# A change to a kernel

A Trainium2 kernel in Tile. Each change is traced through the code before it is run; then its result is given, and at the end why.

## The inputs

From the reference program:

~~~python
D_MODEL = 1024
BATCH = 1
SEQ = 512
DEPTH = 2
CHUNK = 64
Q_BLOCK = 128
MEM_LEN = 256
MLA_HEADS = 8
QK_NOPE_DIM = 64
QK_ROPE_DIM = 32
V_HEAD_DIM = 64
Q_LORA_RANK = 256
KV_LORA_RANK = 256
MLA_WIDTH = MLA_HEADS * V_HEAD_DIM
CONV_WIDTH = D_MODEL - MLA_WIDTH
CONV_TAPS = 31
IN_COLS = Q_LORA_RANK + KV_LORA_RANK + QK_ROPE_DIM + 2 * CONV_WIDTH
XA_HEADS = 4
XA_HEAD_DIM = D_MODEL // XA_HEADS
FFN_HIDDEN = ((8 * D_MODEL + 3 * 256 - 1) // (3 * 256)) * 256
ALPHA = (2.0 * DEPTH) ** 0.25
BETA = (8.0 * DEPTH) ** -0.25
ROPE_BASE = 10000.0
LN_EPS = 1e-5
RMS_EPS = 1e-6
kernel_name = "hybrid_mla_conformer_deepnorm_encoder"
~~~

The reference program's inputs, by name, type and shape:

~~~text
x: float32 [1, 512, 1024]
mem: float32 [1, 256, 1024]
positions: int32 [1, 512]
mix_w_in: float32 [2, 1024, 1568]
mix_b_in: float32 [2, 1568]
mla_q_norm: float32 [2, 256]
mla_w_uq: float32 [2, 256, 768]
mla_kv_norm: float32 [2, 256]
mla_w_ukv: float32 [2, 256, 1024]
conv_dw_w: float32 [2, 31, 512]
conv_dw_b: float32 [2, 512]
conv_norm_g: float32 [2, 512]
conv_norm_b: float32 [2, 512]
mix_w_o: float32 [2, 1024, 1024]
ln1_g: float32 [2, 1024]
ln1_b: float32 [2, 1024]
xa_w_q: float32 [2, 1024, 1024]
xa_w_kv: float32 [2, 1024, 2048]
xa_w_o: float32 [2, 1024, 1024]
ln2_g: float32 [2, 1024]
ln2_b: float32 [2, 1024]
ffn_w_in: float32 [2, 1024, 5632]
ffn_w_down: float32 [2, 2816, 1024]
ln3_g: float32 [2, 1024]
ln3_b: float32 [2, 1024]
~~~

## The kernel

This version passes the check below. Parts that the changes do not touch are left out, as marked.

~~~python
from contextlib import ExitStack, contextmanager
import concourse.bass as bass
import concourse.tile as tile
from concourse import mybir
from concourse._compat import with_exitstack
from concourse.masks import make_identity
F32 = mybir.dt.float32
F32R = mybir.dt.float32r
I32 = mybir.dt.int32
AF = mybir.ActivationFunctionType
ALU = mybir.AluOpType
AX = mybir.AxisListType
PSUM = bass.MemoryType.PSUM
DRAM = bass.MemoryType.DRAM
P = 128
D = 1024
SEQ = 512
DEPTH = 2
NT = SEQ // P
KD = D // P
MEM = 256
HEADS = 8
NOPE, ROPE, VD = 64, 32, 64
QR, KVR = 256, 256
CW = 512
TAPS = 31
CIN = QR + KVR + ROPE
XH = 4
FFN = 2816
NJ = FFN // P
ALPHA = (2.0 * DEPTH) ** 0.25
LN_EPS = 1e-5
RMS_EPS = 1e-6
MLA_SCALE = (NOPE + ROPE) ** -0.5
XA_SCALE = (D // XH) ** -0.5
NEG = -float(2.0 ** 100)
RESIDENT = 4
RING = 7
RAW = 3
BIG = 26
SCRATCH = 9
POOL_TILES = (1,)
PS_TILES = (1,)
OUT_ORDER = (0, 1, 4, 5, 6, 7, 2, 3)
ITEMS = 3
ET = mybir.EngineType
ORDERED = (ET.PE, ET.DVE, ET.Activation, ET.Pool, ET.SP)
INV_FREQ = [
# ... lines 49 to 53 left out
TURN_BITS = 0x28BE60DB9391054A7F09
TURN_PARTS = [((TURN_BITS >> (80 - 12 * (i + 1))) & 0xFFF) * 2.0 ** (-12 * (i + 1)) for i in range(6)]
TWO_PI = 6.283185307179586
class Event:
    time = None
class Weave:
    HOP = 0.15
    SLACK = 0.05
    def __init__(self, **slots):
        self.clock = dict.fromkeys(("PE", "DVE", "ACT", "POOL", "DMA"), 0.0)
        self.slots = {k: [0.0] * n for k, n in slots.items()}
        self.streams = []
    def add(self, rank, gen):
        s = {"rank": rank, "gen": gen, "ready": 0.0, "last": None, "req": None}
        s["req"] = next(gen, None)
        if s["req"] is not None:
            self.streams.append(s)
    def start(self, s):
        eng, _, get, _, wait, _, _, _ = s["req"]
        t = max(s["ready"] + (0.0 if eng == s["last"] else self.HOP), self.clock[eng])
        for e in wait:
            if e.time is None:
                return None
            t = max(t, e.time)
        for k in set(get):
            if len(self.slots[k]) < get.count(k):
                return None
            t = max(t, sorted(self.slots[k])[get.count(k) - 1])
        return t
    def run(self):
        while self.streams:
# ... lines 85 to 95 left out
            t, _, s = min(picks, key=lambda x: x[0])
            eng, cost, get, put, wait, fire, lag, _ = s["req"]
            for k in get:
                self.slots[k].remove(min(self.slots[k]))
# ... lines 100 to 108 left out
            if s["req"] is None:
                self.streams.remove(s)
def step(eng, cost, get=(), put=(), wait=(), fire=None, lag=0.0, rank=None):
    return eng, cost, get, put, wait, fire, lag, rank
def pe(n, width, m=P, **kw):
    return step("PE", n * max(width * 0.4219, 0.833 * m) * 1e-3, **kw)
def dve(width, n=1, fixed=70, **kw):
    return step("DVE", n * (width * 1.0417 + fixed) * 1e-3, **kw)
def act(width, n=1, fixed=150, **kw):
    return step("ACT", n * (width * 0.833 + fixed) * 1e-3, **kw)
def pool(cost, **kw):
    return step("POOL", cost, **kw)
def dma(kib, **kw):
    return step("DMA", max(0.5, kib * 0.0031), lag=1.7, **kw)
@contextmanager
def issue_order(tc, engines):
# ... lines 125 to 130 left out
    for i in traced[start:]:
        if i.engine in engines:
            if i.engine in prev:
                tc.add_manual_dep(i, prev[i.engine].name,
# ... lines 135 to 138 left out
def encoder(ctx: ExitStack, tc: tile.TileContext, x_in, mem_in, pos_in, wu, wc, wuq, wukv, wo,
            xq, xk, xv, xo, fin, fdn, vec, row, out):
    nc = tc.nc
    const = ctx.enter_context(tc.tile_pool(name="const", bufs=1))
    rawp = ctx.enter_context(tc.tile_pool(name="rawp", bufs=RAW))
    wring = ctx.enter_context(tc.tile_pool(name="wring", bufs=RING))
    big = ctx.enter_context(tc.tile_pool(name="big", bufs=BIG))
    s2 = ctx.enter_context(tc.tile_pool(name="s2", bufs=SCRATCH))
    small = ctx.enter_context(tc.tile_pool(name="small", bufs=6))
    vecp = ctx.enter_context(tc.tile_pool(name="vecp", bufs=1))
    stg = ctx.enter_context(tc.tile_pool(name="stg", bufs=1))
    acc = ctx.enter_context(tc.tile_pool(name="acc", bufs=4, space=PSUM))
    ps = ctx.enter_context(tc.tile_pool(name="ps", bufs=3, space=PSUM))
    cv = ctx.enter_context(tc.tile_pool(name="cv", bufs=1, space=PSUM))
    dram = ctx.enter_context(tc.tile_pool(name="dram", bufs=1, space=DRAM))
    ALL = slice(None)
    def accb():
        return acc.tile([P, 512], F32, name="accb", tag="accb")
    turns = {"n": 0, "of": 4}
    def psb():
        turns["n"] += 1
        if turns["of"] > 1 and turns["n"] % turns["of"] == 0:
            return convb()
        return ps.tile([P, 512], F32, name="psb", tag="psb")
    def convb():
        return cv.tile([P, 512], F32, name="convb", tag="convb")
    def bigt(shape, dt=F32R, name="bigt"):
        return big.tile(shape, dt, name=name, tag="big")
    def pair_tile(name):
        t = bigt([P, 2, SEQ], name=name)
        return t[:, 0], t[:, 1]
    def scr(dt=F32, name="scr"):
        return s2.tile([P, 544], dt, name=name, tag="s2")
    def sm(n, name="sm"):
        return small.tile([P, n], F32, name=name, tag=f"sm{n}")
    def split(src, hi, lo, scale=None):
        if scale is None:
            nc.scalar.copy(hi, src)
            nc.vector.tensor_tensor(lo, src, hi.bitcast(F32), op=ALU.subtract)
        else:
            nc.scalar.activation(hi, src, AF.Copy if isinstance(scale, float) else AF.Identity, scale=scale)
            nc.vector.scalar_tensor_tensor(out=lo, in0=src, scalar=scale, in1=hi.bitcast(F32),
                                           op0=ALU.mult, op1=ALU.subtract)
    def split_steps(src, hi, lo, scale=None, get=(), put=(), fire=None, rank=None):
        n = 1
        for d in src.shape[1:]:
            n *= d
        yield act(n, fixed=60 if scale is None else 150, get=get, rank=rank)
        if scale is None:
            nc.scalar.copy(hi, src)
        else:
            nc.scalar.activation(hi, src, AF.Copy if isinstance(scale, float) else AF.Identity, scale=scale)
        yield dve(n, put=put, fire=fire, rank=rank)
        if scale is None:
            nc.vector.tensor_tensor(lo, src, hi.bitcast(F32), op=ALU.subtract)
        else:
            nc.vector.scalar_tensor_tensor(out=lo, in0=src, scalar=scale, in1=hi.bitcast(F32),
                                           op0=ALU.mult, op1=ALU.subtract)
    def mm3(o, l, r, first, last):
        nc.tensor.matmul(o, l[0], r[0], start=first, stop=False)
        nc.tensor.matmul(o, l[0], r[1], start=False, stop=False)
        nc.tensor.matmul(o, l[1], r[0], start=False, stop=last)
    def cut(pair, *idx):
        return pair[0][idx], pair[1][idx]
    def view(pair, pattern, **kw):
        return pair[0].rearrange(pattern, **kw), pair[1].rearrange(pattern, **kw)
    def blk(i, n=P):
        return slice(i * n, (i + 1) * n)
    def fetch(src, n=1024, pieces=1):
        raw = rawp.tile([P, 1088], F32, name="raw")
        for i in range(pieces):
            nc.sync.dma_start(out=raw[:, blk(i, n // pieces)], in_=src[:, blk(i, n // pieces)])
        return raw
    def weights(src, n=1024, pooled=False, raw=None, pieces=1):
        raw = fetch(src, n) if raw is None else raw
        hi = wring.tile([P, 1088], F32R, name="whi")
        lo = wring.tile([P, 1088], F32R, name="wlo")
        for i in range(pieces):
            sl = blk(i, n // pieces)
            if pooled:
                nc.scalar.copy(hi[:, sl], raw[:, sl])
                nc.gpsimd.tensor_tensor(lo[:, sl], raw[:, sl], hi[:, sl].bitcast(F32), op=ALU.subtract)
            else:
                split(raw[:, sl], hi[:, sl], lo[:, sl])
        return hi[:, :n], lo[:, :n]
    def added_weights(src):
        raw = fetch(src)
        hi = wring.tile([P, 1088], F32R, name="whi")
        lo = wring.tile([P, 1088], F32R, name="wlo")
        nc.scalar.copy(hi[:, :1024], raw[:, :1024])
        nc.scalar.activation(lo[:, :1024], hi[:, :1024].bitcast(F32), AF.Copy, scale=-1.0)
        nc.gpsimd.dma_start(out=lo[:, :1024], in_=src, accum_op=ALU.add)
        return hi[:, :1024], lo[:, :1024]
    class Unit:
        def __init__(self, src, n=1024, gain=None, vector=False):
            self.src, self.n, self.gain, self.vector = src, n, gain, vector or gain is not None
            self.fetched, self.ready = Event(), Event()
            self.raw, self.w = None, None
    def fetching(units):
        for u in units:
            yield dma(u.n // 2, get=("raw",), fire=u.fetched)
            u.raw = fetch(u.src, u.n)
    def splitting(units):
        for u in units:
            yield act(u.n, fixed=80 if u.gain is None else 150, get=("ring",), wait=(u.fetched,))
            raw = u.raw[:, :u.n]
            hi = wring.tile([P, 1088], F32R, name="whi")[:, :u.n]
            lo = wring.tile([P, 1088], F32R, name="wlo")[:, :u.n]
# ... lines 247 to 259 left out
    def moving(src, c=512):
        return view(weights(src, 2 * c), "p (k c) -> p k c", c=c)
    ident = const.tile([P, P], F32, name="ident")
    make_identity(nc, ident)
    mhalf = const.tile([P, 2], F32, name="mhalf")
    nc.vector.memset(mhalf, -0.5)
    maskp = const.tile([P, NT, 2 * ROPE], F32, name="maskp")
    kx = const.tile([P, NT, P], F32, name="kx")
# ... lines 268 to 274 left out
    cosT = const.tile([P, NT, 16], F32, name="cosT")
    sinT = const.tile([P, NT, 16], F32, name="sinT")
    def rope_tables():
        posi = const.tile([P, NT], I32, name="posi")
        nc.gpsimd.dma_start(out=posi, in_=pos_in)
        posf = const.tile([P, NT], F32, name="posf")
# ... lines 281 to 283 left out
        def t64():
            return work[:, next(used), :]
# ... lines 286 to 290 left out
        ah = small.tile([P, 64], F32R, name="ah", bufs=1)
# ... lines 292 to 296 left out
        def whole(dst, src):
            nc.vector.tensor_copy(n, src)
            nc.vector.tensor_copy(m, n)
            nc.vector.tensor_tensor(dst, src, m, op=ALU.subtract)
        tiny = t64()
        nc.vector.tensor_scalar(tiny, ahf, TURN_PARTS[5], None, op0=ALU.mult)
        for src, i in ((al, 4), (ahf, 4), (al, 3), (al, 2), (ahf, 3)):
# ... lines 304 to 306 left out
        for first, (src, i) in enumerate(((ahf, 0), (al, 0), (ahf, 1), (al, 1), (ahf, 2))):
# ... lines 308 to 330 left out
    def load_x(src, tiles=range(NT), pieces=1):
        x = []
        for t in tiles:
            xt = bigt([P, D], F32, name="x")
            for i in range(pieces):
                nc.sync.dma_start(out=xt[:, blk(i, D // pieces)], in_=src[blk(t), blk(i, D // pieces)])
            x.append(xt)
        return x
    def new_xT():
        return [(bigt([P, 2, SEQ], name="xTh"), bigt([P, 2, SEQ], name="xTl")) for _ in range(KD // 2)]
    def xk_of(xT, k):
        return xT[k // 2][0][:, k % 2, :], xT[k // 2][1][:, k % 2, :]
    def transpose_x(xt, t, xT):
        for half in range(2):
            pt = psb()
            for k in range(4):
                nc.tensor.transpose(pt[:, blk(k)], xt[:, blk(half * 4 + k)], ident)
            pv = pt.rearrange("p (a k c) -> p a k c", k=2, c=P)
            for a in range(2):
                nc.scalar.copy(xT[half * 2 + a][0][:, :, blk(t)], pv[:, a])
            for a in range(2):
                hi, lo = xT[half * 2 + a]
                nc.vector.tensor_tensor(lo[:, :, blk(t)], pv[:, a], hi[:, :, blk(t)].bitcast(F32), op=ALU.subtract)
    def load_gb(l, i):
        gb = []
        for j in range(2):
            g = bigt([P, D], F32, name="gb")
            nc.gpsimd.dma_start(out=g, in_=row[l, 2 * i + j:2 * i + j + 1, :].partition_broadcast(P))
            gb.append(g)
        return gb
    def rsqrt(src, eps, scale=None):
        n = src.shape[-1]
        v = sm(n, "ve")
        if scale is None:
            nc.gpsimd.tensor_scalar(v, src, eps, None, op0=ALU.add)
        else:
            nc.gpsimd.tensor_scalar(v, src, scale, eps, op0=ALU.mult, op1=ALU.add)
        r = sm(n, "rstd")
        nc.gpsimd.tensor_tensor(r, v, mhalf[:, 0:n], op=ALU.pow)
        return r
    class Norm:
        def __init__(self, xt, gb):
            self.x, self.gb = xt, gb
            self.st = small.tile([P, 2, 6], F32, name="st", tag="st")
        def half(self, i, y):
            z = self.x[:, blk(i, 512)]
            nc.vector.scalar_tensor_tensor(out=z, in0=z, scalar=ALPHA, in1=y, op0=ALU.mult, op1=ALU.add)
            nc.vector.bn_stats(self.st[:, i, :], z)
        def finish(self, keep=None, pieces=1):
            mv = sm(2, "mv")
            nc.vector.bn_aggr(mv, self.st)
            rstd = rsqrt(mv[:, 1:2], LN_EPS)
            for i in range(pieces):
                x, g, b = (v[:, blk(i, D // pieces)] for v in (self.x, *self.gb))
                nc.vector.scalar_tensor_tensor(out=x, in0=x, scalar=mv[:, 0:1], in1=g,
                                               op0=ALU.subtract, op1=ALU.mult)
                nc.vector.scalar_tensor_tensor(out=x, in0=x, scalar=rstd, in1=b, op0=ALU.mult, op1=ALU.add)
                if keep is not None:
                    keep(x, blk(i, D // pieces))
    class Block:
        def __init__(self, src, pooled=False, added=False):
            self.src, self.pooled, self.added, self.w, self.o = src, pooled, added, None, None
            self.raw, self.pieces = None, 1
        def fetch(self, pieces=1):
            self.pieces, self.raw = pieces, fetch(self.src, pieces=pieces)
        def load(self):
            if self.w is None and self.added:
                self.w = view(added_weights(self.src), "p (k c) -> p k c", c=P)
            elif self.w is None:
                self.w = view(weights(self.src, pooled=self.pooled, raw=self.raw, pieces=self.pieces),
                              "p (k c) -> p k c", c=P)
            return self
        def part(self, xT, sl):
            self.load()
            if self.o is None:
                self.o = accb()
            for k in range(KD):
                mm3(self.o[:, sl], cut(self.w, ALL, k, ALL), cut(xk_of(xT, k), ALL, sl), k == 0, k == KD - 1)
        def first(self, xT):
            self.part(xT, slice(0, 256))
        def done(self, xT):
            self.part(xT, slice(0 if self.o is None else 256, 512))
            return self.o
# ... lines 414 to 435 left out
    mkv = [dram.tile([XH, P, 1024], F32, name=f"mkv{l}") for l in range(DEPTH)]
    def memory_kv(l, wk, wv, begin, stored):
        memT = []
        for m in range(2):
            yield dma(512, get=("big",) * (5 if m == 0 else 1), wait=(begin,), rank=-3)
            if m == 0:
                memT.extend((bigt([P, 4, MEM], name="mTh"), bigt([P, 4, MEM], name="mTl")) for _ in range(2))
            raw = bigt([P, D], F32, name="mem")
            nc.sync.dma_start(out=raw, in_=mem_in[blk(m), :])
            for half in range(2):
                yield pe(4, P, get=("ps",), rank=-3)
                pt = psb()
                for k in range(4):
                    nc.tensor.transpose(pt[:, blk(k)], raw[:, blk(half * 4 + k)], ident)
                hi, lo = memT[half]
                yield from split_steps(pt.rearrange("p (k c) -> p k c", c=P), hi[:, :, blk(m)], lo[:, :, blk(m)],
                                       put=("ps", "big") if half else ("ps",), rank=-3)
        def mk(k, sl=ALL):
            return cut(memT[k // 4], ALL, k % 4, sl)
        for h in range(XH):
            for d in range(2):
                unit = wk[2 * h + d]
                yield pe(24, MEM, wait=(unit.ready,), get=() if d else ("fill",), put=("ring",))
                w = view(unit.w, "p (k c) -> p k c", c=P)
                if d == 0:
                    o = accb()
                for k in range(KD):
                    mm3(o[:, blk(d, MEM)], cut(w, ALL, k, ALL), mk(k), k == 0, k == KD - 1)
            yield act(512, fixed=60, put=("fill",), rank=65)
            st = stg.tile([P, 512], F32, name="st")
            nc.scalar.copy(st, o)
            nc.sync.dma_start(out=mkv[l][h, :, 0:512], in_=st)
        for h in range(XH):
            for m in range(2):
                yield pe(24, MEM, wait=(wv[2 * h].ready, wv[2 * h + 1].ready), get=() if m else ("fill",),
                         put=("ring", "ring") if m else ())
                w = [view(wv[2 * h + u].w, "p (k c) -> p k c", c=MEM) for u in range(2)]
                if m == 0:
                    o = accb()
                for k in range(KD):
                    mm3(o[:, blk(m, MEM)], mk(k, blk(m)), cut(w[k // 4], ALL, k % 4, ALL), k == 0, k == KD - 1)
            last = h == XH - 1
            yield act(512, fixed=60, put=("fill",) + ("big",) * 4 * last, rank=65, fire=stored if last else None)
            st = stg.tile([P, 512], F32, name="st")
            nc.scalar.copy(st, o)
            nc.sync.dma_start(out=mkv[l][h, :, 512:1024], in_=st)
    def mixer_blocks(l):
        return [Block(wu[l, (m % 2) * 4 + m // 2], m >= 3) for m in range(8)]
    def mixer(l, xT, blocks, x_src):
        v = vecp.tile([P, 148], F32, name="vec")
        nc.gpsimd.dma_start(out=v, in_=vec[l])
        hv = vecp.tile([P, 136], F32, name="hvec")
# ... lines 488 to 494 left out
        summed = [ch[m // 2][:, m % 2, :] if m not in POOL_TILES else vecp.tile([P, SEQ], F32, name=f"cs{m}")
                  for m in range(4)]
        def tap(m, d):
            j = m * TAPS + TAPS - 1 - d
            return taps[:, j:j + 1]
        def conv_pool(m):
            src, o = ch[m // 2][:, m % 2, :], summed[m]
            yield act(SEQ, wait=(gated[m],), rank=20)
            nc.scalar.activation(o, src, AF.Identity, scale=tap(m, 0), bias=dw_b[:, m:m + 1])
            for d in range(1, TAPS):
                yield act(SEQ - d, get=("scr",))
                part = scr()[:, :SEQ - d]
                nc.scalar.activation(part, src[:, :SEQ - d], AF.Identity, scale=tap(m, d))
                yield pool((SEQ - d) * 2.1e-3 + 0.14, lag=0.1, put=("scr",), fire=conved[m] if d == TAPS - 1 else None)
                nc.gpsimd.tensor_tensor(o[:, d:], o[:, d:], part, op=ALU.add)
        def convolution(m):
            src, bank = ch[m // 2][:, m % 2, :], "ps" if m in PS_TILES else "cv"
            yield act(SEQ, wait=(gated[m],), get=(bank,), rank=20)
            o = psb() if m in PS_TILES else convb()
            nc.scalar.activation(o, src, AF.Identity, scale=tap(m, 0), bias=dw_b[:, m:m + 1])
            for d in range(1, TAPS):
                yield dve(SEQ - d, fixed=130, lag=1.0 if d == TAPS - 1 else 0.13)
                nc.vector.scalar_tensor_tensor(out=o[:, d:], in0=src[:, :SEQ - d], scalar=tap(m, d),
                                               in1=o[:, d:], op0=ALU.mult, op1=ALU.add)
            yield act(SEQ, fixed=60, put=(bank,), rank=20, fire=conved[m])
            nc.scalar.copy(summed[m], o)
        def block_steps(b, unit):
# ... lines 522 to 526 left out
            for part in range(2):
                yield pe(3 * KD // 2, 512, wait=() if unit is None else (unit.ready,),
                         get=(("acc",) + (("gate",) if b % 2 == 0 else ())) if part == 0 else ())
                if part == 0:
# ... lines 531 to 535 left out
        def gates():
            for m in range(4):
                yield from block_steps(2 * m, u_u.get(2 * m))
                yield act(512, get=("scr", "scr"), put=("ring", "acc"))
                a1s.append(scr()[:, :512])
                nc.scalar.activation(a1s[m], blocks[2 * m].o, AF.Identity, bias=b_a[:, m:m + 1])
                yield from block_steps(2 * m + 1, u_u.get(2 * m + 1))
                yield step("PE", 0.0, fire=gate_made[m])
        def gated_steps(m):
            yield act(512, wait=(gate_made[m],), put=("ring", "fill" if m == 3 else "acc"))
            th = scr()[:, :512]
            nc.scalar.activation(th, blocks[2 * m + 1].o, AF.Tanh, scale=0.5, bias=b_g2[:, m:m + 1])
            yield dve(512, put=("scr", "scr", "gate"), fire=gated[m])
            nc.vector.scalar_tensor_tensor(out=ch[m // 2][:, m % 2, :], in0=th, scalar=1.0, in1=a1s[m],
                                           op0=ALU.add, op1=ALU.mult)
        turns["of"] = 1
        a1s, gate_made = [], [Event() for _ in range(4)]
        begun = sum(b.o is not None for b in blocks)
        loaded = sum(b.w is not None for b in blocks)
        wv = Weave(acc=4 - begun, fill=0, ps=3, cv=1, big=BIG - 10, raw=RAW, ring=RING - loaded, scr=SCRATCH - 1,
                   q=2, gate=2)
        def series(src, n, length=1024, gains=None, vector=False):
            return [Unit(src[u], length, None if gains is None else gains[:, u:u + 1], vector) for u in range(n)]
        u_u = {b: Unit(blocks[b].src) for b in range(8) if blocks[b].w is None}
        wc_u, wkv, wq = series(wc[l], 4, 2 * CIN), series(wukv[l], 2, gains=kn), series(wuq[l], 2, 768, qn)
# ... lines 561 to 566 left out
        cT, c_ready = [], [[Event() for _ in range(NT)] for _ in range(2)]
        roped = [Event() for _ in range(NT)]
        def latent(t):
            o = []
            for half in range(2):
                cs = blk(half, 272)
                for k2 in range(4):
                    put = ("ring", "big", "big") if t == NT - 1 and half else ()
                    get = (("ps",), ("ps", "scr"))[half] if k2 == 0 else ()
                    yield pe(6, 272, wait=(wc_u[k2].ready,), get=get, put=put)
                    if k2 == 0:
                        o.append(psb())
# ... lines 579 to 599 left out
            ra = small.tile([P, 2, 16], F32, name="ra", bufs=2)
            rb = small.tile([P, 2, 16], F32, name="rb", bufs=2)
            nc.gpsimd.tensor_tensor(ra, kr, cosT[:, t:t + 1, :].broadcast_to([P, 2, 16]), op=ALU.mult)
            nc.gpsimd.tensor_tensor(rb, kr, sinT[:, t:t + 1, :].broadcast_to([P, 2, 16]), op=ALU.mult)
            for o in (32, 64):
                nc.gpsimd.tensor_tensor(kx[:, t, o:o + 16], ra[:, 0], rb[:, 1], op=ALU.subtract)
                nc.gpsimd.tensor_tensor(kx[:, t, o + 16:o + 32], ra[:, 1], rb[:, 0], op=ALU.add)
            yield pe(4, P, get=("ps",) + (("big",) * 4 if t == 0 else ()), put=("scr",))
            pt = psb()
            for i in range(4):
                nc.tensor.transpose(pt[:, blk(i)], c[:, blk(i)], ident)
            if not cT:
                cT.extend((bigt([P, 2, SEQ], name="cTh"), bigt([P, 2, SEQ], name="cTl")) for _ in range(2))
            pv = pt.rearrange("p (a k c) -> p a k c", k=2, c=P)
            for a in (1, 0):
                yield from split_steps(pv[:, a], cT[a][0][:, :, blk(t)], cT[a][1][:, :, blk(t)],
                                       put=() if a else ("ps",), fire=c_ready[a][t])
        for t in range(NT):
            wv.add(t, latent(t))
        kxT_box, kx_ready = [], Event()
        def key_rotary():
            yield pe(4, P, wait=roped, get=("ps", "big"))
            kxp = psb()
            for t in range(NT):
                nc.tensor.transpose(kxp[:, blk(t)], kx[:, t, :], ident)
            kxT = bigt([P, 2, SEQ], name="kxT")
            kxT_box.append(kxT)
            yield from split_steps(kxp, kxT[:, 0], kxT[:, 1], put=("ps",), fire=kx_ready)
        wv.add(4.5, key_rotary())
        kts, k_ready = {}, [[Event(), Event()] for _ in range(4)]
        q_ready = [[Event() for _ in range(NT)] for _ in range(4)]
        pair_done = [Event() for _ in range(4)]
        def keys(pair):
            before = (pair_done[pair - 2],) if pair >= 2 else ()
            yield dma(512, wait=(kx_ready,) + before, get=("big", "big"))
            tiles = [bigt([P, 2, SEQ], name="kt") for _ in range(2)]
            for par in range(2):
                oth = blk(1 - par, 64)
                nc.sync.dma_start(out=tiles[par][oth, :, :].bitcast(F32), in_=kxT_box[0][oth, :, :].bitcast(F32))
            yield pe(6, SEQ, wait=(wkv[0].ready, wkv[1].ready, *c_ready[1]), get=("acc",),
                     put=("ring", "ring") if pair == 3 else ())
            o = accb()
            for k in range(2):
                mm3(o, cut(wkv[k].w, ALL, blk(pair)), cut(cT[1], ALL, k, ALL), k == 0, k == 1)
            kts[pair] = [(kt[:, 0, :], kt[:, 1, :]) for kt in tiles]
            for par, kt in enumerate(tiles):
                own = blk(par, 64)
                yield from split_steps(o[own, :], kt[own, 0, :], kt[own, 1, :], put=("acc",) if par else (),
                                       fire=k_ready[pair][par])
        qTs = {}
        def queries(pair, t):
            before = (pair_done[pair - 2],) if pair >= 2 else ()
            yield pe(6, 192, wait=(wq[0].ready, wq[1].ready, c_ready[0][t]) + before,
                     get=("acc", "scr", "q") + (("big", "big") if t == 0 else ()),
                     put=("ring", "ring") if pair == 3 and t == 3 else ())
            if pair not in qTs:
                qTs[pair] = (bigt([P, 2, SEQ], name="qTh"), bigt([P, 2, SEQ], name="qTl"))
            qT = qTs[pair]
            o = accb()
            for k in range(2):
                mm3(o[:, :192], cut(cT[0], ALL, k, blk(t)), cut(wq[k].w, ALL, blk(pair, 192)), k == 0, k == 1)
            qs = scr(name="qs")
            nc.gpsimd.tensor_copy(qs[:, 96:160], maskp[:, t, :])
            yield act(64, 3, fixed=70)
            nc.scalar.copy(qs[:, 0:64], o[:, 0:64])
            nc.scalar.copy(qs[:, 192:256], o[:, 96:160])
            nc.scalar.copy(qs[:, 256:320].rearrange("p (h c) -> p h c", c=32),
                           o[:, :192].rearrange("p (h c) -> p h c", c=96)[:, :, 64:96])
            yield pool(1.3)
            oh = qs[:, 256:320].rearrange("p (h c) -> p h c", c=32)
            ra = small.tile([P, 2, 32], F32, name="qra", bufs=2)
            rb = small.tile([P, 2, 32], F32, name="qrb", bufs=2)
            for tab, dst in ((cosT, ra), (sinT, rb)):
                for hf in range(2):
                    nc.gpsimd.tensor_tensor(dst[:, :, blk(hf, 16)], oh[:, :, blk(hf, 16)],
                                            tab[:, t:t + 1, :].broadcast_to([P, 2, 16]), op=ALU.mult)
            dst = qs[:, 64:256].rearrange("p (a c) -> p a c", a=2)
            nc.gpsimd.tensor_tensor(dst[:, :, 0:16], ra[:, :, 0:16], rb[:, :, 16:32], op=ALU.subtract)
            nc.gpsimd.tensor_tensor(dst[:, :, 16:32], ra[:, :, 16:32], rb[:, :, 0:16], op=ALU.add)
            yield pe(2, P)
            for h in range(2):
                nc.tensor.transpose(o[:, 256 + h * P:256 + (h + 1) * P], qs[:, blk(h)], ident)
            yield from split_steps(o[:, 256:512].rearrange("p (h c) -> p h c", c=P), qT[0][:, :, blk(t)],
                                   qT[1][:, :, blk(t)], MLA_SCALE, put=("acc", "scr", "q"), fire=q_ready[pair][t])
        vt, v_ready = [None] * NT, [Event() for _ in range(NT)]
        def values(t):
            yield pe(6, SEQ, wait=(wkv[0].ready, wkv[1].ready, c_ready[1][t]), get=("acc", "big"))
            o = accb()
            for k in range(2):
                mm3(o, cut(cT[1], ALL, k, blk(t)), cut(wkv[k].w, ALL, slice(512, 1024)), k == 0, k == 1)
            vt[t] = pair_tile("vv")
            yield from split_steps(o, vt[t][0], vt[t][1], put=("acc",), fire=v_ready[t])
        items = [(pair, t, hs) for pair in range(4)
                 for t, hs in ((0, (0, 1)), (1, (0, 1)), (2, (0,)), (2, (1,)), (3, (0,)), (3, (1,)))]
        ya, outs = [None] * 4, [None] * 4
        mixed = [Event() for _ in items]
        def item_steps(n_item, pair, t, hs):
            nk = (t + 1) * P
            n = len(hs)
            before = ()
            if n_item >= ITEMS:
                before = (mixed[n_item - ITEMS],)
            yield pe(3 * n, nk, wait=(q_ready[pair][t],) + tuple(k_ready[pair][p_] for p_ in hs) + before,
                     get=("ps", "scr"))
            qT = qTs[pair]
            sp = psb()
            for i, par in enumerate(hs):
                mm3(sp[:, blk(i, nk)], cut(qT, ALL, par, blk(t)), cut(kts[pair][par], ALL, slice(0, nk)), True, True)
            yield dve(n * nk)
            mx, su, ri = sm(2, "mx"), sm(2, "su"), sm(2, "ri")
            nc.vector.tensor_reduce(mx[:, :n], sp[:, :n * nk].rearrange("p (h k) -> p h k", k=nk), axis=AX.X,
                                    op=ALU.max, negate=True)
            yield act(nk, n, put=("ps",))
            p = scr(name="p")
            for i in range(n):
                nc.scalar.activation(p[:, blk(i, nk)], sp[:, blk(i, nk)], AF.Exp, bias=mx[:, i:i + 1],
                                     accum_out=su[:, i:i + 1])
            yield dve(1)
            nc.vector.reciprocal(ri[:, :n], su[:, :n])
            yield step("DVE", n * (nk * 0.52 + 70) * 1e-3)
            for i in range(n):
                nc.vector.tensor_scalar(p[:, blk(i, nk)], p[:, blk(i, nk)], ri[:, i:i + 1], None, op0=ALU.mult)
            nb = n * (t + 1)
            yield pe(nb, P, get=("ps", "scr", "scr"), put=("scr",))
            pt = psb()
            for b in range(nb):
                nc.tensor.transpose(pt[:, blk(b)], p[:, blk(b)], ident)
            ph, pl = scr(F32R, "ph"), scr(F32R, "pl")
            yield from split_steps(pt[:, :nb * P], ph[:, :nb * P], pl[:, :nb * P], put=("ps",))
            yield pe(3 * nb, P, 64, wait=tuple(v_ready[:t + 1]) + ((mixed[n_item - 1],) if n_item else ()),
                     get=("acc", "acc") if t == 0 else ("big",) if t == NT - 1 and hs[0] == 0 else (),
                     put=("scr", "scr"), fire=mixed[n_item])
            if outs[pair] is None:
                outs[pair] = (accb(), accb())
            for i, par in enumerate(hs):
                for b in range(t + 1):
                    mm3(outs[pair][par][0:64, blk(t)], cut(vt[b], ALL, blk(2 * pair + par, VD)),
                        (ph[:, blk(i * (t + 1) + b)], pl[:, blk(i * (t + 1) + b)]), b == 0, b == t)
            if t == NT - 1:
                par = hs[0]
                if ya[pair] is None:
                    ya[pair] = pair_tile("ya")
                rows = blk(par, 64)
                yield from split_steps(outs[pair][par][0:64, :], ya[pair][0][rows, :], ya[pair][1][rows, :],
                                       put=("acc",) + ("big",) * 4 * par, fire=pair_done[pair] if par else None)
        for pair in range(4):
            wv.add(5 + 10 * pair, keys(pair))
            for t in range(NT):
                wv.add(5.1 + 10 * pair + 0.1 * t, queries(pair, t))
                if pair == 0:
                    wv.add(5.7 + 0.1 * t, values(t))
        for n_item, (pair, t, hs) in enumerate(items):
            wv.add(10 + 10 * pair + n_item % 6, item_steps(n_item, pair, t, hs))
        stored = Event()
        wv.add(65, memory_kv(l, wk_u, wv_u, units[6].fetched, stored))
        for m in range(4):
            if m in POOL_TILES:
                wv.add(68, conv_pool(m))
            else:
                wv.add(70 + m, convolution(m))
        wv.add(-1, gates())
        for m in range(4):
            wv.add(-1, gated_steps(m))
        yc, yc_ready = [None] * NT, [Event() for _ in range(NT)]
        def conv_out(t):
            yield pe(4, P, wait=conved, get=("ps", "scr", "scr"))
            pt = psb()
            for m in range(4):
                nc.tensor.transpose(pt[:, blk(m)], summed[m][:, blk(t)], ident)
            yield dve(512)
            st = small.tile([P, 1, 6], F32, name="st1")
            nc.vector.bn_stats(st[:, 0, :], pt)
            mv = sm(2, "mv")
            nc.vector.bn_aggr(mv, st)
            yield pool(1.0)
            rstd = rsqrt(mv[:, 1:2], LN_EPS)
            yield dve(512, put=("ps",))
            xh = scr()[:, :512]
            nc.vector.tensor_scalar(xh, pt, mv[:, 0:1], rstd, op0=ALU.subtract, op1=ALU.mult)
            yield pe(4, P, get=("ps",))
            pb = psb()
            for m in range(4):
                nc.tensor.transpose(pb[:, blk(m)], xh[:, blk(m)], ident)
            th = scr()[:, :512]
            z2 = xh
            yield act(P, 8, put=("ps",))
            for m in range(4):
                nc.scalar.activation(th[:, blk(m)], pb[:, blk(m)], AF.Tanh, scale=cg2[:, m:m + 1],
# ... lines 788 to 793 left out
            yield from split_steps(z2, yc[t][0], yc[t][1], get=("big",), put=("scr",), fire=yc_ready[t])
        for t in range(NT):
            wv.add(60 + t, conv_out(t))
        def y_tok(k, t):
            if k < 4:
                return cut(ya[k], ALL, blk(t))
            return cut(yc[t], ALL, blk(k - 4))
        o0 = [None] * NT
        def output_half(t):
            bank, after = ((("fill",), (stored,)), (("cv",), (stored,)), (("acc",), (*q_ready[3], *k_ready[3])),
                           (("acc",), (pair_done[3],)))[t]
            for i, k in enumerate(OUT_ORDER):
                yield pe(3, 512, wait=(wo_u[k // 2].ready, pair_done[k] if k < 4 else yc_ready[t]) + after,
                         get=bank if i == 0 else ())
                if i == 0:
                    o0[t] = convb() if t == 1 else accb()
                w = view(wo_u[k // 2].w, "p (k c) -> p k c", c=512)
                mm3(o0[t], y_tok(k, t), cut(w, ALL, k % 2, ALL), i == 0, i == KD - 1)
# ... lines 812 to 820 left out
        def second_half(t):
            o = psb()
            for k in range(KD):
                mm3(o, y_tok(k, t), cut(w1[k // 2], ALL, k % 2, ALL), k == 0, k == KD - 1)
            return [o]
        return x, tail(x, gb, lambda t: [o0[t]], second_half, nxt), nxt
    def cross_blocks(l):
        return [Block(xq[l, b]) for b in range(KD)]
    def cross(l, x, xT, blocks):
        yx = []
        def query(h, d):
            o = blocks[2 * h + d].done(xT)
            qt = pair_tile("xq")
            split(o, qt[0], qt[1], XA_SCALE)
            return qt
        def memory(h):
            raw = rawp.tile([P, 1088], F32, name="raw")
            nc.sync.dma_start(out=raw[:, :1024], in_=mkv[l][h])
            kvh, kvl = bigt([P, 1024], name="kvh"), bigt([P, 1024], name="kvl")
            split(raw[:, :1024], kvh, kvl)
            return view((kvh, kvl), "p (a m) -> p a m", m=MEM)
# ... lines 842 to 861 left out
        def turn(ps_):
            pp = []
            for m in range(2):
                pt = psb()
                for t in range(NT):
                    nc.tensor.transpose(pt[:, blk(t)], ps_[t // 2][:, blk((t % 2) * 2 + m)], ident)
                ph, pl = scr(F32R, "ph")[:, :512], scr(F32R, "pl")[:, :512]
                split(pt, ph, pl)
                pp.append((ph, pl))
            return pp
        def mix(kv, pp):
            for d in range(2):
                o = psb()
                for m in range(2):
                    mm3(o, cut(kv, ALL, 2 + m, blk(d)), pp[m], m == 0, m == 1)
                y = pair_tile("yx")
                split(o, y[0], y[1])
                yx.append(y)
# ... lines 880 to 893 left out
        def first_half(u):
            if u < 3:
                ws.append(moving(xo[l, 0, u + 1]))
            if not o0:
                o0.extend(accb() for _ in range(NT))
            for k in (2 * u, 2 * u + 1):
                for t in range(NT):
                    mm3(o0[t], cut(yx[k], ALL, blk(t)), cut(ws[u], ALL, k % 2, ALL), k == 0, k == KD - 1)
# ... lines 902 to 914 left out
        def second_half(t):
            o = psb()
            for k in range(KD):
                mm3(o, cut(yx[k], ALL, blk(t)), cut(w1[k // 2], ALL, k % 2, ALL), k == 0, k == KD - 1)
            return [o]
        return tail(x, gb, lambda t: [o0[t]], second_half, nxt), nxt
    def ffn_blocks(l):
        return [Block(fin[l, (j % 2) * NJ + j // 2], added=j >= 3) for j in range(2 * NJ)]
    def ffn(l, x, xT, blocks, keep):
# ... lines 924 to 935 left out
        def operands(j):
            w = added_weights(fdn[l, j])
            hs = pair_tile("hs")
            split(hid[j // 2][:, j % 2, :], hs[0], hs[1])
            return w, hs
        def step(j, t, half, w, hs):
            mm3(o[half][t], cut(hs, ALL, blk(t)), cut(w, ALL, blk(half, 512)), j == 0, j == NJ - 1)
        for j in range(NJ - RESIDENT):
# ... lines 944 to 949 left out
        def finish(t):
            for half in range(2):
                for j, w, hs in rest:
                    step(j, t, half, w, hs)
            return [o[0][t], o[1][t]]
        return tail(x, gb, lambda t: [], finish, nxt, keep), nxt
    xs = dram.tile([SEQ, D], F32, name="xs")
# ... lines 957 to 974 left out
    for l in range(DEPTH):
        x, xT, blocks = mixer(l, xT, blocks, x_in if l == 0 else xs)
        xT, blocks = cross(l, x, xT, blocks)
        def keep(t, rows, cols):
            if l == DEPTH - 1:
                nc.sync.dma_start(out=out[blk(t), cols], in_=rows)
            else:
                nc.gpsimd.dma_start(out=xs[blk(t), cols], in_=rows)
        xT, blocks = ffn(l, x, xT, blocks, keep)
def _layout(i):
    import numpy as np
    L = DEPTH
    def stationary(w):
        n = w.shape[2] // P
        return w.reshape(L, KD, P, n, P).transpose(0, 3, 2, 1, 4).reshape(L, n, P, KD * P)
    def moving(w, c):
        n = w.shape[2] // c
        return w.reshape(L, 4, 2, P, n, c).transpose(0, 4, 1, 3, 2, 5).reshape(L, n, 4, P, 2 * c)
    def cols(v):
        return v.reshape(L, -1, P).transpose(0, 2, 1)
    w_in, b_in = i["mix_w_in"], i["mix_b_in"]
# ... lines 996 to 999 left out
    bias = np.concatenate([b_in[:, :CIN], i["ln1_g"][:, CIN:]], axis=1)
# ... lines 1001 to 1021 left out
def kernel(**inputs):
# ... lines 1023 to 1027 left out
    for name, a in _layout({k: np.asarray(v) for k, v in inputs.items()}).items():
        a = np.ascontiguousarray(a)
        arrays[f"in_{name}"] = a
        args.append(nc.dram_tensor(f"in_{name}", a.shape, mybir.dt.from_np(a.dtype), kind="ExternalInput").ap())
    args.append(nc.dram_tensor("out_y", (SEQ, D), F32, kind="ExternalOutput").ap())
# ... lines 1033 to 1037 left out
~~~

## The check

Each version is built for the chip and then run in the instruction-level simulator with its race detector on. The run must end, and the outputs must be finite and agree with the reference within bounds. A version can fail by a data race, a semaphore race, a deadlock, NaN or inf, wrong values, a read of memory that it has not written, or a refusal by the build. The simulator fills memory that was never written with NaN and refuses most reads of bytes that still belong to an earlier tile. Tile gives a tile its slot at its first write; tiles of one tag take their slots in the order in which the code first writes them, while other ready work may be reordered; a deadlock over slots is found when the kernel is built. The race detector takes semaphore waits and drains, with what follows from them, as order. Queue order serves between TensorE's matmuls and transposes, except in the row-tile case below; on another engine it does not order a compute instruction's write after an earlier compute instruction's read, whatever the distance. It also counts as data races, when nothing orders them, two engines on one PSUM bank and 32-partition quadrant, reads included; two matmuls from different row tiles of one tiling mode into one bank and quadrant; and two Pool instructions in which different Q7 cores both read or both write the same 16 partitions, the cores being counted from each operand's start partition. A wait on an engine's compute instruction covers its earlier compute instructions. Most reads of SBUF or PSUM bytes last written under another tensor's name are refused, padding included.

## Change 1, to the kernel above

~~~diff
--- before.py
+++ after.py
@@ -636,8 +636,7 @@
             for par in range(2):
                 oth = blk(1 - par, 64)
                 nc.sync.dma_start(out=tiles[par][oth, :, :].bitcast(F32), in_=kxT_box[0][oth, :, :].bitcast(F32))
-            yield pe(6, SEQ, wait=(wkv[0].ready, wkv[1].ready, *c_ready[1]), get=("acc",),
-                     put=("ring", "ring") if pair == 3 else ())
+            yield pe(6, SEQ, wait=(wkv[0].ready, wkv[1].ready, *c_ready[1]), get=("acc",))
             o = accb()
             for k in range(2):
                 mm3(o, cut(wkv[k].w, ALL, blk(pair)), cut(cT[1], ALL, k, ALL), k == 0, k == 1)
@@ -650,8 +649,7 @@
         def queries(pair, t):
             before = (pair_done[pair - 2],) if pair >= 2 else ()
             yield pe(6, 192, wait=(wq[0].ready, wq[1].ready, c_ready[0][t]) + before,
-                     get=("acc", "scr", "q") + (("big", "big") if t == 0 else ()),
-                     put=("ring", "ring") if pair == 3 and t == 3 else ())
+                     get=("acc", "scr", "q") + (("big", "big") if t == 0 else ()))
             if pair not in qTs:
                 qTs[pair] = (bigt([P, 2, SEQ], name="qTh"), bigt([P, 2, SEQ], name="qTl"))
             qT = qTs[pair]
@@ -687,69 +685,111 @@
             o = accb()
             for k in range(2):
                 mm3(o, cut(cT[1], ALL, k, blk(t)), cut(wkv[k].w, ALL, slice(512, 1024)), k == 0, k == 1)
-            vt[t] = pair_tile("vv")
-            yield from split_steps(o, vt[t][0], vt[t][1], put=("acc",), fire=v_ready[t])
-        items = [(pair, t, hs) for pair in range(4)
-                 for t, hs in ((0, (0, 1)), (1, (0, 1)), (2, (0,)), (2, (1,)), (3, (0,)), (3, (1,)))]
-        ya, outs = [None] * 4, [None] * 4
+            vt[t] = bigt([P, HEADS, 2, VD], name="vv")
+            yield from split_steps(o.rearrange("p (h c) -> p h c", c=VD), vt[t][:, :, 0, :], vt[t][:, :, 1, :],
+                                   put=("acc",), fire=v_ready[t])
+        items = [(pair, ts, par) for pair in range(4)
+                 for ts, par in (((0, 1), 0), ((0, 1), 1), ((2,), 0), ((3,), 0), ((2,), 1), ((3,), 1))]
+        ya, outs = [None] * 4, [[None, None] for _ in range(4)]
         mixed = [Event() for _ in items]
-        def item_steps(n_item, pair, t, hs):
-            nk = (t + 1) * P
-            n = len(hs)
+        late, begun = {}, [Event() for _ in range(HEADS)]
+        def average(o, h, ph, pl, t0):
+            n = t0 + 2
+            def part(b, p_, start, stop):
+                cols = slice(t0 * P, n * P) if b <= t0 else blk(t0 + 1)
+                mv = p_[:, b] if b <= t0 else p_[:, b, 1]
+                nc.tensor.matmul(o[:, cols], vt[b][:, h].rearrange("p a c -> p (a c)"), mv, start=start, stop=stop)
+            part(0, ph, True, False)
+            for b in range(1, n):
+                part(b, ph, False, False)
+                part(b, pl, False, False)
+            part(0, pl, False, True)
+        def item_steps(n_item, pair, ts, par):
+            width = [(t + 1) * P for t in ts]
+            at = [0, width[0]]
+            nk = sum(width)
             before = ()
             if n_item >= ITEMS:
                 before = (mixed[n_item - ITEMS],)
-            yield pe(3 * n, nk, wait=(q_ready[pair][t],) + tuple(k_ready[pair][p_] for p_ in hs) + before,
-                     get=("ps", "scr"))
+            yield step("PE", 3 * sum(max(0.109, w * 0.0004219 + 0.013) for w in width),
+                       wait=tuple(q_ready[pair][t] for t in ts) + (k_ready[pair][par],) + before, get=("ps", "scr"))
             qT = qTs[pair]
             sp = psb()
-            for i, par in enumerate(hs):
-                mm3(sp[:, blk(i, nk)], cut(qT, ALL, par, blk(t)), cut(kts[pair][par], ALL, slice(0, nk)), True, True)
-            yield dve(n * nk)
+            for i, t in enumerate(ts):
+                mm3(sp[:, at[i]:at[i] + width[i]], cut(qT, ALL, par, blk(t)),
+                    cut(kts[pair][par], ALL, slice(0, width[i])), True, True)
+            yield dve(nk, fixed=70 * len(ts))
             mx, su, ri = sm(2, "mx"), sm(2, "su"), sm(2, "ri")
-            nc.vector.tensor_reduce(mx[:, :n], sp[:, :n * nk].rearrange("p (h k) -> p h k", k=nk), axis=AX.X,
-                                    op=ALU.max, negate=True)
-            yield act(nk, n, put=("ps",))
+            for i in range(len(ts)):
+                nc.vector.tensor_reduce(mx[:, i:i + 1], sp[:, at[i]:at[i] + width[i]], axis=AX.X, op=ALU.max,
+                                        negate=True)
+            yield act(nk, fixed=150 * len(ts), put=("ps",))
             p = scr(name="p")
-            for i in range(n):
-                nc.scalar.activation(p[:, blk(i, nk)], sp[:, blk(i, nk)], AF.Exp, bias=mx[:, i:i + 1],
-                                     accum_out=su[:, i:i + 1])
+            for i in range(len(ts)):
+                sl = slice(at[i], at[i] + width[i])
+                nc.scalar.activation(p[:, sl], sp[:, sl], AF.Exp, bias=mx[:, i:i + 1], accum_out=su[:, i:i + 1])
             yield dve(1)
-            nc.vector.reciprocal(ri[:, :n], su[:, :n])
-            yield step("DVE", n * (nk * 0.52 + 70) * 1e-3)
-            for i in range(n):
-                nc.vector.tensor_scalar(p[:, blk(i, nk)], p[:, blk(i, nk)], ri[:, i:i + 1], None, op0=ALU.mult)
-            nb = n * (t + 1)
-            yield pe(nb, P, get=("ps", "scr", "scr"), put=("scr",))
+            nc.vector.reciprocal(ri[:, :len(ts)], su[:, :len(ts)])
+            yield step("DVE", (nk * 0.52 + 70 * len(ts)) * 1e-3)
+            for i in range(len(ts)):
+                sl = slice(at[i], at[i] + width[i])
+                nc.vector.tensor_scalar(p[:, sl], p[:, sl], ri[:, i:i + 1], None, op0=ALU.mult)
+            nb = nk // P
+            h = 2 * pair + par
+            if ts == (0, 1):
+                yield pe(nb, P, get=("ps", "scr", "scr"), put=("scr",))
+                pt = psb()
+                for i, src in enumerate((0, 1, None, 2)):
+                    if src is not None:
+                        nc.tensor.transpose(pt[:, blk(i)], p[:, blk(src)], ident)
+                ph, pl = (scr(F32R, n_)[:, :512].rearrange("p (b t c) -> p b t c", t=2, c=P) for n_ in ("ph", "pl"))
+                pv = pt.rearrange("p (b t c) -> p b t c", t=2, c=P)
+                yield from split_steps(pv[:, 0], ph[:, 0], pl[:, 0])
+                yield from split_steps(pv[:, 1, 1], ph[:, 1, 1], pl[:, 1, 1], put=("ps",))
+                yield step("PE", 0.46, wait=tuple(v_ready[:2]) + ((mixed[n_item - 1],) if n_item else ()),
+                           get=("acc",), put=("scr", "scr"), fire=mixed[n_item])
+                outs[pair][par] = accb()
+                average(outs[pair][par], h, ph, pl, 0)
+                return
+            first = ts == (2,)
+            yield pe(nb, P, get=("ps",) + ("big", "big") * first, put=("scr",), wait=() if first else (begun[h],),
+                     fire=begun[h] if first else None)
             pt = psb()
             for b in range(nb):
                 nc.tensor.transpose(pt[:, blk(b)], p[:, blk(b)], ident)
-            ph, pl = scr(F32R, "ph"), scr(F32R, "pl")
-            yield from split_steps(pt[:, :nb * P], ph[:, :nb * P], pl[:, :nb * P], put=("ps",))
-            yield pe(3 * nb, P, 64, wait=tuple(v_ready[:t + 1]) + ((mixed[n_item - 1],) if n_item else ()),
-                     get=("acc", "acc") if t == 0 else ("big",) if t == NT - 1 and hs[0] == 0 else (),
-                     put=("scr", "scr"), fire=mixed[n_item])
-            if outs[pair] is None:
-                outs[pair] = (accb(), accb())
-            for i, par in enumerate(hs):
-                for b in range(t + 1):
-                    mm3(outs[pair][par][0:64, blk(t)], cut(vt[b], ALL, blk(2 * pair + par, VD)),
-                        (ph[:, blk(i * (t + 1) + b)], pl[:, blk(i * (t + 1) + b)]), b == 0, b == t)
-            if t == NT - 1:
-                par = hs[0]
-                if ya[pair] is None:
-                    ya[pair] = pair_tile("ya")
-                rows = blk(par, 64)
-                yield from split_steps(outs[pair][par][0:64, :], ya[pair][0][rows, :], ya[pair][1][rows, :],
-                                       put=("acc",) + ("big",) * 4 * par, fire=pair_done[pair] if par else None)
+            if first:
+                late[h] = [bigt([P, 4, 2, P], name=n_) for n_ in ("ph", "pl")]
+            ph, pl = late[h]
+            i = 0 if first else 1
+            yield from split_steps(pt[:, :nk].rearrange("p (b c) -> p b c", c=P), ph[:, 0:nb, i], pl[:, 0:nb, i],
+                                   put=("ps",), fire=mixed[n_item] if first else None)
+            if first:
+                return
+            yield step("PE", 0.94, wait=tuple(v_ready) + (mixed[n_item - 1],),
+                       get=("scr",) + (("big",) if par == 0 else ()), put=("big", "big"), fire=mixed[n_item])
+            average(outs[pair][par], h, ph, pl, 2)
+            if ya[pair] is None:
+                ya[pair] = pair_tile("ya")
+            rows, other = blk(par, 64), blk(1 - par, 64)
+            o, y = outs[pair][par], scr(name="y")[:, :512]
+            yield act(512, fixed=60)
+            nc.scalar.copy(y[rows, :], o[other, :])
+            yield dve(512, put=("acc",))
+            nc.vector.tensor_tensor(y[rows, :], o[rows, :], y[rows, :], op=ALU.add)
+            yield from split_steps(y[rows, :], ya[pair][0][rows, :], ya[pair][1][rows, :],
+                                   put=("scr",) + ("big",) * 4 * par, fire=pair_done[pair] if par else None)
         for pair in range(4):
             wv.add(5 + 10 * pair, keys(pair))
             for t in range(NT):
                 wv.add(5.1 + 10 * pair + 0.1 * t, queries(pair, t))
                 if pair == 0:
                     wv.add(5.7 + 0.1 * t, values(t))
-        for n_item, (pair, t, hs) in enumerate(items):
-            wv.add(10 + 10 * pair + n_item % 6, item_steps(n_item, pair, t, hs))
+        for n_item, (pair, ts, par) in enumerate(items):
+            wv.add(10 + 10 * pair + n_item % 6, item_steps(n_item, pair, ts, par))
+        def released(n, after):
+            yield step("PE", 0.0, wait=after, put=("big",) * n + ("ring", "ring"))
+        wv.add(-1, released(2, (*q_ready[2], *q_ready[3])))
+        wv.add(-1, released(3, (*k_ready[2], *k_ready[3], *v_ready)))
         stored = Event()
         wv.add(65, memory_kv(l, wk_u, wv_u, units[6].fetched, stored))
         for m in range(4):
~~~

### Trace

1. The hunks, in order.
- `keys`: the `put=("ring", "ring")` of pair 3 goes.
- `queries`: the `put=("ring", "ring")` of pair 3, t 3 goes.
- `values`: `vt[t]` becomes one `big` tile `[P, HEADS, 2, VD]`, hi at index 0 and lo at index 1.
- `items`: now `(pair, ts, par)`; `outs` is per pair and par.
- New `average`: plain matmuls into an `accb` bank, 128 output partitions.
- `item_steps`: scores at offsets `at`; branch `(0, 1)` uses `scr` tiles; branches `(2,)` and `(3,)` share two `big` tiles `late[h]`; the epilogue adds the two partition halves through a `scr` tile `y`.
- New `released` streams return 5 "big" and 4 "ring" counts to the Weave.

2. `vt`. 8 × 2 × 64 × 4 bytes = 4096 bytes a partition, the size of a pair tile. `split_steps` writes both halves under the name `vv` before `v_ready[t]` fires. The stationary operand `vt[b][:, h]` merged as `(a c)` is a contiguous [128, 128]: output partitions 0–63 receive Vhi·P and 64–127 receive Vlo·P. With `ph` and `pl` both streamed, the sum of the halves is (Vhi+Vlo)(Phi+Plo), the full product.

3. Scores. For `ts == (0, 1)`: `width` = [128, 256], `at` = [0, 128], `nk` = 384 of the bank's 512 columns. Does the second group's `start=True` harm the first? The Trainium skill, "PSUM — Partial Sum Buffer", states that a first matmul clears written-bits over the bank but leaves the data, and that matmuls complete in program order. The first group's three matmuls are finished, and only VectorE and ScalarE read columns 0:128 afterwards. For `(2,)` `nk` = 384, for `(3,)` 512; `p` has 544 columns. `mx`, `su` and `ri` are written and read over the same `len(ts)` columns.

4. Branch `(0, 1)`, who writes what. Blocks of `p`: 0 is (t0, key 0), 1 is (t1, key 0), 2 is (t1, key 1). `enumerate((0, 1, None, 2))` places them at `pt` blocks 0, 1, 3. In the `(b t c)` view these are [0,0], [0,1], [1,1]; block 2, [1,0], stays unwritten. Is it read? The splits read `pv[:, 0]` (blocks 0, 1) and `pv[:, 1, 1]` (block 3) only. In `average` with `t0` = 0, `n` = 2: b = 0 reads `p_[:, 0]` into columns 0:256, b = 1 reads `p_[:, 1, 1]` into `blk(1)` = 128:256. Neither `ph[:, 1, 0]` nor `pl[:, 1, 0]` is touched. The first matmul has `start=True` over 0:256 on 128 partitions, the other three add where it set the bits.

5. Branches `(2,)` and `(3,)`. `first` writes `ph[:, 0:3, 0]`; the second writes `ph[:, 0:4, 1]`; [3,0] stays unwritten. `average` with `t0` = 2, `n` = 4: b = 0, 1, 2 read `p_[:, b]` into 256:512, b = 3 reads `p_[:, 3, 1]` into 384:512. Is `[:, 0:3, 0]` traced before `average`? `begun[h]` only guarantees that `late[h]` exists, since it fires at the step whose code assigns it. The data order comes from `wait=... (mixed[n_item - 1],)`: for (3,) par 0 at position 3 the predecessor is (2,) par 0, whose `mixed` fires at the lo write of its split; position 5 waits on position 4 likewise.

6. The second group on `outs[pair][par]`. Is the tile assigned and the first group complete? Position 2 waits no predecessor at its end, so position 3 is not chained through it. Position 3's first step waits `mixed[n_item - ITEMS]`, position 0, whose code runs `accb()` and `average(..., 0)`. Position 5 waits `mixed` of position 4, whose first step waited position 1. The `start=True` at 256:512 clears bits only; columns 0:256 get no further matmul. All 512 columns on 128 partitions are written before the epilogue reads them.

7. Epilogue operands. `nc.scalar.copy(y[rows, :], o[other, :])` moves 64 partitions from start 64 to 0 (par 0) or 0 to 64 (par 1). The second shift was already exercised by the removed `split_steps(outs[pair][par][0:64, :], ya[...][rows, :])`; for 64 to 0 the Trainium skill, "SBUF — State Buffer", says each operand takes its partitions from its own dim 0, and names no further limit. `tensor_tensor(y[rows], o[rows], y[rows])` has one PSUM input and one SBUF input, both starting at `rows`; PSUM allows VectorE one tensor input. The two engines touch the same bank but different quadrants, and the add reads `y`, so Tile makes it wait on the copy. The split reads `y[rows]` and `hi[rows]`, two SBUF inputs with one start partition. `y[other]` is never read. `pair_done` fires at position 5; its `before` is position 2 and its chain 4, then 1, so position 3's write of `ya` rows 0:64 is not forced ahead by an event. Position 3 has the lower rank and an earlier ready time, `ya[pair] is None` covers creation either way, and `output_half` further waits on ring and bank counts; the order rests on the clock in `run`, partly left out.

8. Count balance per pair. "scr": position 0 gets 1+2, puts 1+2; (2,) gets 1, puts 1; (3,) gets 1, puts 1, gets 1, puts 1. "ps": two gets, two puts per item. "acc": one get at positions 0, 1, one put at 3, 5. "big": (2,) gets 2, (3,) puts 2; `ya` gets 1; par 1 puts 4 for `kt` and `qT`.

9. `released`. Three counts stand for `cT[1]` (2) and `kxT` (1), two for `cT[0]`. Are their readers traced? `cT[1]` is read by `keys` and `values`, `kxT` by the DMAs in `keys`; pairs 0 and 1 precede because `keys(2)` and `keys(3)` wait `pair_done`. `cT[0]` is read by all `queries`, covered by `q_ready[2]`, `q_ready[3]`. The ring puts move later: before, pair 3's step could put while pair 2 still read the weights, and now both pairs and `values` are covered. Previously these five were never returned, so the counts match real releases.

10. Can "big" run dry? Start 16; `latent` puts 2 for each of 4 `k2` at the last tile, 24 in all. Standing: `cT` 4, `kxT` 1, `vt` 4, two pairs of `kt`/`qT` 8, `memory_kv` up to 5, `yc` 4: 26 if all coincide, before `ya` and `late`. `memory_kv` returns its four at `stored`, which needs "ring" and "fill", and `yc` starts only after the 31-tap convolutions, by which time early pairs have returned theirs. After `released`: 24 − 4 `vt` − 8 − 4 `yc` − 4 `memT` − 3 `ya` leaves 1, plus `late` needing 2 until `stored` or `pair_done[2]` frees 4. A stall is possible in count, dependent on the clock. `run`, `splitting`, `block_steps`, `latent` and `conv_out` are partly left out.

11. Weighing. No printed line gives a certain fault: unwritten blocks are skipped, accumulation flags hold, counts balance. The riskiest new access is `average(outs[pair][par], h, ph, pl, 2)` reading `late[h]`, closed by its wait on `mixed[n_item - 1]`. The remaining risk is a shortage of `big` slots at build, then the `ya` order. A pass is the likelier outcome.

Verdict before the run: it passes the check (chance of passing: 66 in 100).

### Result

The version read memory that it had not written, or went out of bounds.

~~~text
RuntimeError: Attempt to read data for sbuf tensor ya_9710 (id: 1342) accessed memory that's potentially conflicting with
  - kt_8765 (line 166, id: 1184)
~~~

## Trying a fix

Step 7 found this gap: `ya_9710` (id 1342) was read in bytes still held by `kt_8765` (line 166, id 1184), the missing half being rows 0:64. A repair must order par 0's split before `pair_done`, without letting step 10's shortage stall it.

~~~diff
--- before.py
+++ after.py
@@ -694,4 +694,5 @@
         mixed = [Event() for _ in items]
         late, begun = {}, [Event() for _ in range(HEADS)]
+        halved = [Event() for _ in range(4)]
         def average(o, h, ph, pl, t0):
             n = t0 + 2
@@ -766,6 +767,6 @@
             if first:
                 return
-            yield step("PE", 0.94, wait=tuple(v_ready) + (mixed[n_item - 1],),
-                       get=("scr",) + (("big",) if par == 0 else ()), put=("big", "big"), fire=mixed[n_item])
+            yield step("PE", 0.94, wait=tuple(v_ready) + (mixed[n_item - 1],) + ((halved[pair],) if par else ()),
+                       get=("scr",), put=("big",) * (1 + par), fire=mixed[n_item])
             average(outs[pair][par], h, ph, pl, 2)
             if ya[pair] is None:
@@ -778,5 +779,5 @@
             nc.vector.tensor_tensor(y[rows, :], o[rows, :], y[rows, :], op=ALU.add)
             yield from split_steps(y[rows, :], ya[pair][0][rows, :], ya[pair][1][rows, :],
-                                   put=("scr",) + ("big",) * 4 * par, fire=pair_done[pair] if par else None)
+                                   put=("scr",) + ("big",) * 4 * par, fire=pair_done[pair] if par else halved[pair])
         for pair in range(4):
             wv.add(5 + 10 * pair, keys(pair))
~~~

Par 1 now waits on `halved[pair]`, fired by par 0's low split, so `pair_done` covers both row halves and the returned `kt` and `qT` counts. Par 0 takes no extra "big": `average` finishes with two `late` tiles, `ya` inherits one and the other is returned. The net count is unchanged. The added wait moves the clock's picks, so a shortage of "big" or "scr" elsewhere remains the main risk; the direct fault should be gone. Chance of passing: 77 in 100.

The patched version passed the check.

The run confirms that the patched version passes the simulator's check; it was not run on a chip. The patch cures the fault, since `pair_done[pair]` now follows both `ya` writers. It orders a little more than it must: `halved[pair]` holds back the tracing of par 1's `average`, where only the step that fires `pair_done[pair]` had to wait. The event orders the tracing and adds no wait between engines by itself. That rows 0:64 were missing is inferred, not in the message; that position 5 was picked before position 3's split also rests on lines of `run` that are left out, and the change to the "big" counts was not tested alone.

## Why change 1 failed

The rule that decides the case comes from the code and the message: a read traced before its write gets no dependence on it and finds the old bytes. The likely reader is `mm3(o0[t], y_tok(k, t), ...)` in `output_half`, which takes all 128 partitions.

The original kernel also fired `pair_done` at par 1 only. There par 1's matmul step waited `mixed[n_item - 1]`, par 0's matmul step, and par 0's split then led by the clock. A chip would multiply leftover values, giving wrong results.

The trace in hindsight. Step 7 reached the gap, then softened it with "Position 3 has the lower rank and an earlier ready time": the rank is as the code gives it, but the ready time was assumed, and neither makes a wait. The printed `get=("scr",) + (("big",) if par == 0 else ())` shows that position 3 can stall on a count that step 10 itself found scarce, while position 5's same step gets only "scr".

"`output_half` further waits on ring and bank counts" is false as protection. It takes no ring count itself and takes its bank only `if i == 0`; for the later `k` = 2, 3 in `OUT_ORDER`, `pair_done[k]` is the only gate that concerns `ya`. "`ya[pair] is None` covers creation" says nothing of the unwritten rows.

Step 11 named `average(outs[pair][par], h, ph, pl, 2)` as riskiest, though a wait closes it, and ranked the one read that no line closed last. The deadlock over `big` slots that it put first among the remaining risks did not appear in either run. The counts of steps 8 and 10 recount correctly.

To carry over. When a change reorders work items or drops a link from a chain of trace-order events, check each event that announces a tile written in parts by several streams: every writer of the part that its reader takes must come before it, through waits or through the order of steps in one stream, unless the reader waits for that writer in another way. Rank or an expected ready time does not close the gap, least of all when the earlier writer needs a scarce count.
